# A change to a kernel

A Trainium2 kernel in Tile. Each change is traced through the code before it is run; then its result is given, and at the end why.

## The inputs

From the reference program:

~~~python
D_MODEL = 1024
BATCH = 1
SEQ = 256
DEPTH = 2
N_MIXERS = 2
N_POOL_LAYERS = (DEPTH + 1) // 2
N_MOBA_LAYERS = DEPTH // 2
POOL_WINDOWS = (2, 4, 8, 16)
N_POOL_GROUPS = len(POOL_WINDOWS)
POOL_GROUP = D_MODEL // N_POOL_GROUPS
HEAD_DIM = 64
N_HEADS = D_MODEL // HEAD_DIM
MOBA_BLOCK = 256
MOBA_TOPK = 3
Q_CHUNK = 128
NUM_BUCKETS = 32
MAX_DISTANCE = 1024
D_FF = 4 * D_MODEL
EPS = 1e-6
kernel_name = "hybrid_pool_moba_adaln_block"
_drawn_inputs = setup_inputs
def setup_inputs(seed: int = 0) -> dict:
    key = jax.random.key(seed)
    ks = jax.random.split(key, 16)
    f32 = jnp.float32
    D = D_MODEL
    nrm = lambda k, shape, s: jax.random.normal(k, shape, f32) * s
    return {
        "x": nrm(ks[0], (BATCH, SEQ, D), 1.0),
        "c": nrm(ks[1], (BATCH, D), 1.0),
        "rel_bias": nrm(ks[2], (NUM_BUCKETS, N_HEADS), 0.5),
        "w_mod": nrm(ks[3], (DEPTH, D, 6 * D), 0.5 * D ** -0.5),
        "b_mod": nrm(ks[4], (DEPTH, 6 * D), 0.02),
        "norm_mix": 1.0 + nrm(ks[5], (DEPTH, D), 0.02),
        "norm_mlp": 1.0 + nrm(ks[6], (DEPTH, D), 0.02),
        "w_pool": nrm(ks[7], (N_POOL_LAYERS, N_POOL_GROUPS, POOL_GROUP, POOL_GROUP), POOL_GROUP ** -0.5),
        "pool_scale": 1.0 + nrm(ks[8], (N_POOL_LAYERS, D), 0.05),
        "w_qkv": nrm(ks[9], (N_MOBA_LAYERS, D, 3 * D), D ** -0.5),
        "w_o": nrm(ks[10], (N_MOBA_LAYERS, D, D), D ** -0.5),
        "w_up": nrm(ks[11], (DEPTH, D, D_FF), D ** -0.5),
        "w_down": nrm(ks[12], (DEPTH, D_FF, D), D_FF ** -0.5),
        "norm_final": 1.0 + nrm(ks[13], (D,), 0.02),
    }
def setup_inputs(seed=0):
    import zlib
    import numpy as np
    out = dict(_drawn_inputs(seed))
    spreads = {}
    factors = {'norm_mix': 8.0,
     'norm_mlp': 4.482,
     'pool_scale': 4.186,
     'norm_final': 7.333,
     'rel_bias': 5.39}
    for name, (base, spread) in spreads.items():
        noise = np.random.default_rng([zlib.crc32(name.encode()), seed]).standard_normal(out[name].shape)
        drawn = base * np.exp(spread * noise) if base else spread * noise
        out[name] = __import__('jax').numpy.asarray(drawn.astype(out[name].dtype))
    for name, factor in factors.items():
        out[name] = (out[name] * factor).astype(out[name].dtype)
    return out
~~~

## The kernel

This version passes the check below.

~~~python
from collections import deque
from contextlib import ExitStack
import concourse.bass as bass
import concourse.tile as tile
from concourse import mybir
from concourse._compat import with_exitstack
F32 = mybir.dt.float32
F32R = mybir.dt.float32r
AF = mybir.ActivationFunctionType
ALU = mybir.AluOpType
AX = mybir.AxisListType
PSUM = bass.MemoryType.PSUM
P = 128
S = 256
D = 1024
KD = D // P
FF = 4 * D
KF = FF // P
H = 16
DH = 64
NP = H // 2
WINDOWS = (2, 4, 8, 16)
PAD = 8
EPS = 1e-6
NBUCKET = 32
REV = P - 1 + S
MASKED = -1e30
TPC = 16
HALF = TPC // 2
LO = S + 2
V_BMOD = 0
V_NMIX = V_BMOD + 2 * 6 * KD
V_NMLP = V_NMIX + 2 * KD
V_PSC = V_NMLP + 2 * KD
V_NF = V_PSC + KD
V_C = V_NF + KD
V_RC = V_C + KD
V_ID = V_RC + 4 * 16
V_ALL = V_ID + P
ON_PE = {(0, 0, 0), (0, 0, 1), (0, 4, 1), (0, 4, 2)}
G_UP0, G_UP1, G_QKV, G_WO = 6, 4, 4, 5
def k_major_first(ns, kt, g):
    return [(n, k) for k in range(kt) for n in ns[:g]] + [(n, k) for n in ns[g:] for k in range(kt)]
UP_ORDER = [k_major_first(list(range(KF)), KD, g) for g in (G_UP0, G_UP1)]
DN_ORDER = k_major_first(list(range(KD)), KF, 0)
QKV_SEQ = [(0, 0), (0, 1)]
for _p in range(1, NP):
    QKV_SEQ += [(_p, 0), (_p, 1), (_p - 1, 2)]
QKV_SEQ += [(NP - 1, 2)]
QKV_ORDER = k_major_first([3 * p + j for p, j in QKV_SEQ], KD, G_QKV)
WO_ORDER = k_major_first(list(range(KD)), KD, G_WO)
UP_STEPS = KF * KD // HALF
DN_STEPS = UP_STEPS
QKV_STEPS = 3 * NP * KD // HALF
WO_STEPS = KD * KD // HALF
STEP_DN0 = UP_STEPS
STEP_QKV = STEP_DN0 + DN_STEPS
STEP_WO = STEP_QKV + QKV_STEPS
STEP_UP1 = STEP_WO + WO_STEPS
STEP_DN1 = STEP_UP1 + UP_STEPS
N_STEPS = STEP_DN1 + DN_STEPS
def spread(first, last, n):
    return [first + (last - first) * i // n for i in range(n)]
LATE_MODS = [(i, m, j) for i, m in ((0, 5), (1, 1), (1, 0), (1, 2), (1, 4), (1, 3), (1, 5)) for j in range(4)]
LATE_STEPS = (
    spread(6, STEP_DN0, 14)
    + spread(STEP_DN0, STEP_QKV - 2, 24)
    + spread(STEP_QKV + 7, STEP_WO - 3, 10)
    + spread(STEP_UP1 + 8, STEP_DN1 - 2, 8)
)
AHEAD = 2
RAW_BUFS = 5
def load_order():
    order = []
    for j in range(4):
        order += [("m", 0, 1, j), ("m", 0, 0, j)]
    order.append(("p",))
    order += [("m", 0, 2, j) for j in range(4)]
    for j in range(4):
        order += [("m", 0, 4, j), ("m", 0, 3, j)]
        if j < 3:
            order.append(("w", j))
    late = 0
    for h in range(4, N_STEPS):
        while late < len(LATE_STEPS) and LATE_STEPS[late] <= h:
            if late % 2 == 0:
                order.append(("m",) + LATE_MODS[late // 2])
            late += 1
        if (h + AHEAD) % 2 == 0 and h + AHEAD < N_STEPS:
            order.append(("w", (h + AHEAD) // 2))
    return order
LOADS = load_order()
@with_exitstack
def tile_hybrid_pool_moba(
    ctx: ExitStack,
    tc: tile.TileContext,
    xT: bass.AP,
    c: bass.AP,
    small: bass.AP,
    rel_bias: bass.AP,
    w_mod: bass.AP,
    w_pool: bass.AP,
    w_all: bass.AP,
    onehot: bass.AP,
    out: bass.AP,
):
    nc = tc.nc
    const = ctx.enter_context(tc.tile_pool(name="const", bufs=1))
    raw_p = ctx.enter_context(tc.tile_pool(name="raw", bufs=RAW_BUFS))
    split_p = ctx.enter_context(tc.tile_pool(name="split", bufs=AHEAD + 1))
    xp = ctx.enter_context(tc.tile_pool(name="xp", bufs=1))
    act = ctx.enter_context(tc.tile_pool(name="act", bufs=1))
    tmp = ctx.enter_context(tc.tile_pool(name="tmp", bufs=2))
    dram = ctx.enter_context(tc.tile_pool(name="dram", bufs=1, space=bass.MemoryType.DRAM))
    ps = ctx.enter_context(tc.tile_pool(name="ps", bufs=8, space=PSUM))
    ctx.enter_context(tc.manual_schedule())
    def bank(name):
        return ps.tile([P, 512], F32, tag="ps", name=name)
    def al_tile(shape, name, dt=F32):
        return act.tile(shape, dt, tag="al", bufs=KF, name=name)
    def hl_tile(name):
        return act.tile([P, 2 * S + 4], F32R, tag="hl", bufs=KD, name=name)
    loaded = {}
    n_issued = [0]
    def issue():
        i = n_issued[0]
        if i == len(LOADS):
            return
        n_issued[0] += 1
        key = LOADS[i]
        src = {"m": lambda: w_mod[key[1], key[2] * 4 + key[3]], "p": lambda: w_pool[0], "w": lambda: w_all[key[1]]}
        t = raw_p.tile([P, TPC * P], F32, tag="raw", name="raw_" + "_".join(str(a) for a in key))
        nc.sync.dma_start(t, src[key[0]]())
        loaded[key] = t
    cb = const.tile([P, D], F32, name="cb")
    nc.scalar.dma_start(cb, bass.AP(tensor=c.tensor, offset=c.offset, ap=[[0, P], [1, D]]))
    vec = const.tile([P, V_ALL], F32, name="vec")
    nc.scalar.dma_start(vec, small)
    x = xp.tile([P, KD, S], F32, name="x")
    xs = [x[:, k] for k in range(KD)]
    for i in range(2):
        h = KD // 2
        nc.sync.dma_start(
            x[:, i * h : (i + 1) * h], xT[:, i * h * S : (i + 1) * h * S].rearrange("p (a b) -> p a b", a=h)
        )
    for _ in range(RAW_BUFS):
        issue()
    ident = vec[:, V_ID : V_ID + P]
    rc = vec[:, V_RC : V_RC + 64].rearrange("p (a b) -> p a b", a=4)
    ones = const.tile([P, 1], F32, name="ones")
    nc.vector.memset(ones, 1.0)
    epsc = const.tile([P, 1], F32, name="epsc")
    nc.vector.memset(epsc, EPS)
    warm = const.tile([P, 1], F32, name="warm")
    nc.scalar.activation(warm, ones, AF.Silu)
    cact = const.tile([P, D], F32, name="cact")
    nc.scalar.activation(cact, cb, AF.Silu)
    ccol = const.tile([P, KD], F32, name="ccol")
    nc.scalar.activation(ccol, vec[:, V_C : V_C + KD], AF.Silu)
    junk = cb
    rb = const.tile([NBUCKET, H], F32, name="rb")
    nc.gpsimd.dma_start(rb, rel_bias)
    oh = const.tile([NBUCKET, S], F32, name="oh")
    nc.gpsimd.dma_start(oh, onehot)
    brow = const.tile([H, REV], F32, name="brow")
    nc.gpsimd.memset(brow[:, : P - 1], MASKED)
    ready = deque()
    def split_half(raw, half, name):
        sl = slice(half * HALF * P, (half + 1) * HALF * P)
        hi = split_p.tile([P, HALF * P], F32R, tag="whi", name=f"{name}_hi")
        lo = split_p.tile([P, HALF * P], F32R, tag="wlo", name=f"{name}_lo")
        nc.scalar.copy(hi, raw[:, sl])
        nc.vector.tensor_sub(lo, raw[:, sl], hi.bitcast(F32))
        if half == 1:
            issue()
        return [(hi[:, t * P : (t + 1) * P], lo[:, t * P : (t + 1) * P]) for t in range(HALF)]
    def split(h):
        if h < N_STEPS:
            ready.extend(split_half(loaded["w", h // 2], h % 2, f"w{h}"))
    def mm_wide(b, w, hl, start, stop):
        hi, lo = w
        nc.tensor.matmul(b, hi, hl[:, : 2 * S], start=start, stop=False)
        nc.tensor.matmul(b[:, S:], lo, hl[:, :S], start=False, stop=stop)
    def mm_sum(dst, w, xh, xl, start, stop):
        hi, lo = w
        nc.tensor.matmul(dst, hi, xh, start=start, stop=False)
        nc.tensor.matmul(dst[:, :S], hi, xl, start=False, stop=False)
        nc.tensor.matmul(dst, lo, xh, start=False, stop=stop)
    mods = {(i, m): const.tile([P, KD], F32, name=f"mod{i}_{m}") for i in range(2) for m in range(6)}
    known = set()
    def mod_bias(layer, m, j):
        b0 = V_BMOD + (layer * 6 + m) * KD + 2 * j
        return vec[:, b0 : b0 + 2]
    def mod_dve(key, a):
        layer, m, j = key
        raw = loaded[("m",) + key].rearrange("p (a b) -> p a b", a=2)
        dst = mods[layer, m][:, 2 * j : 2 * j + 2]
        nc.vector.scalar_tensor_tensor(
            junk, raw[:, a], 1.0, cact, op0=ALU.mult, op1=ALU.mult, accum_out=dst[:, a : a + 1]
        )
        if a == 1:
            nc.vector.tensor_add(dst, dst, mod_bias(*key))
            known.add(key)
            issue()
    pm = {}
    def mod_pe(key):
        w = loaded[("m",) + key].rearrange("p (k n) -> p k n", k=KD)
        pm[key] = bank(f"pm{key[0]}_{key[1]}_{key[2]}")
        for a in range(2):
            for k in range(KD):
                nc.tensor.matmul(
                    pm[key][:, a : a + 1], w[:, k, a * P : (a + 1) * P], ccol[:, k : k + 1],
                    start=k == 0, stop=k == KD - 1,
                )
        issue()
    def mod(*key):
        if key in ON_PE:
            layer, m, j = key
            nc.vector.tensor_add(mods[layer, m][:, 2 * j : 2 * j + 2], pm[key][:, :2], mod_bias(*key))
            known.add(key)
            yield
        else:
            for a in range(2):
                mod_dve(key, a)
                yield
    def weave(*streams):
        streams = list(streams)
        while streams:
            for g in list(streams):
                try:
                    next(g)
                except StopIteration:
                    streams.remove(g)
    def gain(layer, m, v0, g, j0=0, j1=KD):
        assert all((layer, m, j) in known for j in range(j0 // 2, j1 // 2))
        v = v0 + layer * KD
        nc.vector.scalar_tensor_tensor(
            g[:, j0:j1], mods[layer, m][:, j0:j1], 1.0, vec[:, v + j0 : v + j1], op0=ALU.add, op1=ALU.mult
        )
    def modv(layer, m):
        assert all((layer, m, j) in known for j in range(4)), (layer, m)
        return mods[layer, m]
    class Rms:
        def __init__(self, name):
            self.name = name
            self.bank = None
            self.sq = {}
            self.acc = None
        def square(self, k):
            if k == 0:
                t = self.acc = xp.tile([P, S], F32, tag="ssq", bufs=1, name=f"{self.name}_acc")
            else:
                t = self.sq[k] = tmp.tile([P, S], F32, tag="sq", bufs=3, name=f"{self.name}_sq{k}")
            nc.scalar.activation(t, xs[k], AF.Square)
        def fold(self, k):
            if k > 0:
                nc.vector.tensor_add(self.acc, self.acc, self.sq.pop(k))
        def sums(self, sq, stop):
            first = self.bank is None
            if first:
                self.bank = bank(f"{self.name}_rms")
            for t in range(2):
                nc.tensor.matmul(
                    self.bank[:, t : t + 1], sq[:, t * P : (t + 1) * P], ones, start=first and t == 0, stop=stop,
                    skip_group_check=True,
                )
        def rstd(self):
            n = self.name
            s = tmp.tile([P, 2], F32, tag="s", name=f"{n}_s")
            nc.scalar.activation(s, self.bank[:, :2], AF.Sqrt, scale=1.0 / D, bias=epsc)
            v = tmp.tile([P, 2], F32, tag="v", name=f"{n}_v")
            nc.vector.tensor_scalar(v, self.bank[:, :2], -0.5 / D, -0.5 * EPS, op0=ALU.mult, op1=ALU.add)
            y = tmp.tile([P, 2], F32, tag="y", name=f"{n}_y")
            nc.vector.reciprocal(y, s)
            q = tmp.tile([P, 2], F32, tag="q", name=f"{n}_q")
            nc.vector.tensor_mul(q, y, y)
            nc.vector.tensor_mul(q, q, v)
            self.r = tmp.tile([P, 2], F32, tag="r", name=f"{n}_r")
            nc.vector.scalar_tensor_tensor(self.r, q, 1.5, y, op0=ALU.add, op1=ALU.mult)
        def spread(self):
            for t in range(2):
                nc.tensor.matmul(
                    self.bank[:, S + t * P : S + (t + 1) * P], self.r[:, t : t + 1].to_broadcast([P, P]), ident,
                    start=True, stop=True,
                )
            return self.bank[:, S : 2 * S]
        def to_sbuf(self):
            R = tmp.tile([P, S], F32, tag="R", name=f"{self.name}_R")
            nc.scalar.copy(R, self.bank[:, S : 2 * S])
            return R
    def scaled(k, R, name):
        t = al_tile([P, S], f"{name}_xr{k}")
        nc.vector.tensor_mul(t, xs[k], R)
        return t
    def modulated(name, k, xr, gs, sh, t):
        h = modulated_hi(name, k, xr, gs, sh, t)
        modulated_lo(h, t)
    def modulated_hi(name, k, xr, gs, sh, t):
        h = tmp.tile([P, S], F32, tag="h", bufs=3, name=f"{name}_h{k}")
        nc.scalar.activation(h, xr, AF.Identity, bias=sh[:, k : k + 1], scale=gs[:, k : k + 1])
        nc.scalar.copy(t[:, :S], h)
        return h
    def modulated_lo(h, t):
        nc.vector.tensor_sub(t[:, S : 2 * S], h, t[:, :S].bitcast(F32))
    def unnormed(name, k, gs):
        t = hl_tile(f"{name}_raw{k}")
        nc.scalar.activation(t[:, :S], xs[k], AF.Copy, scale=gs[:, k : k + 1])
        nc.vector.scalar_tensor_tensor(
            t[:, LO : LO + S], xs[k], gs[:, k : k + 1], t[:, :S].bitcast(F32), op0=ALU.mult, op1=ALU.subtract
        )
        return t
    def shift_columns(t, k, sh):
        nc.scalar.copy(t[:, S : S + 1], sh[:, k : k + 1])
        nc.vector.tensor_sub(t[:, S + 1 : LO], sh[:, k : k + 1], t[:, S : S + 1].bitcast(F32))
    def unnormed_out(b, R, name):
        u = tmp.tile([P, S], F32, tag="u", bufs=6, name=f"{name}_u")
        nc.vector.tensor_mul(u, b[:, :S], R)
        e = tmp.tile([P, 1], F32, tag="b", bufs=4, name=f"{name}_b")
        nc.vector.tensor_reduce(e, b[:, S:LO], axis=AX.X, op=ALU.add)
        return u, e
    def residual(b, k, gate):
        t = tmp.tile([P, S], F32, tag="rt", name="rt")
        nc.scalar.activation(t, b[:, S:], AF.Copy, scale=gate[:, k : k + 1])
        nc.vector.tensor_add(t, t, xs[k])
        nc.vector.scalar_tensor_tensor(xs[k], b[:, :S], gate[:, k : k + 1], t, op0=ALU.mult, op1=ALU.add)
    def residual_sum(src, k, gate):
        nc.vector.scalar_tensor_tensor(xs[k], src, gate[:, k : k + 1], xs[k], op0=ALU.mult, op1=ALU.add)
    rms = Rms("n0")
    sq = [al_tile([P, 2, S], f"n0_sq{i}") for i in range(4)]
    for i in range(4):
        nc.scalar.activation(sq[i], x[:, 2 * i : 2 * i + 2], AF.Square)
    nc.vector.tensor_add(sq[0], sq[0], sq[1])
    nc.vector.tensor_add(sq[2], sq[2], sq[3])
    nc.vector.tensor_add(sq[0], sq[0], sq[2])
    nc.vector.tensor_add(sq[0][:, 0], sq[0][:, 0], sq[0][:, 1])
    rms.sums(sq[0][:, 0], True)
    gs = const.tile([P, KD], F32, name="gs0_1")
    xr = [None] * KD
    pl = {}
    def norm0():
        rms.rstd()
        rms.spread()
        R = rms.to_sbuf()
        yield
        for k in range(KD):
            xr[k] = scaled(k, R, "n0")
    def pad_tile(name, clear):
        t = al_tile([P, 2, PAD + S], name)
        if clear:
            nc.gpsimd.memset(t[:, :, :PAD], 0.0)
        return t
    def mixer_in(g):
        w = WINDOWS[g]
        gain(0, 1, V_NMIX, gs, 2 * g, 2 * g + 2)
        sh = mods[0, 0]
        h = pad_tile(f"ph{g}", True)
        for a in range(2):
            k = 2 * g + a
            nc.scalar.activation(h[:, a, PAD:], xr[k], AF.Identity, bias=sh[:, k : k + 1], scale=gs[:, k : k + 1])
        yield
        cur, step = h, 1
        while step < w:
            nxt = pad_tile(f"win{g}_{step}", 2 * step < w)
            nc.vector.tensor_add(nxt[:, :, PAD:], cur[:, :, PAD:], cur[:, :, PAD - step : PAD + S - step])
            yield
            cur, step = nxt, 2 * step
        pd = al_tile([P, 2, S], f"pd{g}")
        nc.vector.scalar_tensor_tensor(
            pd, cur[:, :, PAD:], 1.0 / w, h[:, :, PAD:], op0=ALU.mult, op1=ALU.subtract
        )
        e = tmp.tile([P, 2, 16], F32, tag="pe", name=f"pe{g}")
        nc.vector.tensor_mul(
            e[:, :, : w - 1], cur[:, :, PAD : PAD + w - 1], rc[:, g : g + 1, : w - 1].to_broadcast([P, 2, w - 1])
        )
        nc.vector.tensor_sub(pd[:, :, : w - 1], e[:, :, : w - 1], h[:, :, PAD : PAD + w - 1])
        ph = al_tile([P, 2, S], f"plh{g}", F32R)
        nc.scalar.copy(ph, pd)
        yield
        pll = al_tile([P, 2, S], f"pll{g}", F32R)
        nc.vector.tensor_sub(pll, pd, ph.bitcast(F32))
        pl[g] = (ph, pll)
    def chain(*streams):
        for g in streams:
            yield from g
    wp = []
    def pool_weights(half):
        wp.extend(split_half(loaded["p",], half, f"wp{half}"))
        yield
    pools = {}
    def pool_products(g):
        b = bank(f"pool{g}")
        for n in range(2):
            for k in range(2):
                mm_sum(b[:, n * S : (n + 1) * S], wp[4 * g + 2 * n + k], pl[g][0][:, k], pl[g][1][:, k], k == 0, k == 1)
        pools[g] = b
    g1 = const.tile([P, KD], F32, name="g1p")
    def pool_out(g):
        cols = slice(2 * g, 2 * g + 2)
        nc.vector.tensor_mul(g1[:, cols], mods[0, 2][:, cols], vec[:, V_PSC + 2 * g : V_PSC + 2 * g + 2])
        for n in range(2):
            k = 2 * g + n
            residual_sum(pools[g][:, n * S : (n + 1) * S], k, g1)
            if k < KD - 1:
                rms.square(k)
            yield
        for n in range(2):
            k = 2 * g + n
            if k < KD - 1:
                rms.fold(k)
                yield
    weave(norm0(), mod(0, 1, 0))
    mod_pe((0, 0, 0))
    weave(mod(0, 1, 1))
    mod_pe((0, 0, 1))
    weave(mod(0, 0, 0))
    weave(mixer_in(0), mod(0, 1, 2))
    weave(mod(0, 0, 2))
    weave(mod(0, 0, 1))
    weave(mixer_in(1), mixer_in(2), mod(0, 1, 3))
    weave(mod(0, 0, 3))
    weave(mixer_in(3), pool_weights(0))
    weave(pool_weights(1), mod(0, 2, 0))
    for g in range(4):
        pool_products(g)
    rms = Rms("n1")
    weave(pool_out(0), mod(0, 2, 1))
    weave(pool_out(1), mod(0, 2, 2))
    weave(pool_out(2), mod(0, 2, 3))
    weave(pool_out(3))
    rms.square(KD - 1)
    rms.sums(rms.acc, False)
    rms.sums(rms.sq.pop(KD - 1), True)
    weave(mod(0, 4, 0))
    rms.rstd()
    rms.spread()
    R1 = rms.to_sbuf()
    hl = [None] * KD
    gs01 = const.tile([P, KD], F32, name="gs0_4")
    def mlp0_in(j):
        xr = [scaled(2 * j + a, R1, "n1") for a in range(2)]
        if j > 0:
            weave(mod(0, 3, j))
            weave(mod(0, 4, j))
        else:
            weave(mod(0, 3, j))
        gain(0, 4, V_NMLP, gs01, 2 * j, 2 * j + 2)
        for a in range(2):
            k = 2 * j + a
            hl[k] = hl_tile(f"h01_{k}")
            modulated("h01", k, xr[a], gs01, mods[0, 3], hl[k])
    now = [0]
    due = {}
    late = [0]
    def later(d, fn):
        due.setdefault(now[0] + d, []).append(fn)
    def late_mods(h):
        while late[0] < len(LATE_STEPS) and LATE_STEPS[late[0]] <= h:
            mod_dve(LATE_MODS[late[0] // 2], late[0] % 2)
            late[0] += 1
    def next_tile():
        t = now[0]
        todo = due.pop(t, [])
        while todo:
            for fn in todo:
                fn()
            todo = due.pop(t, [])
        if t % HALF == 0:
            h = t // HALF
            if h >= 4:
                late_mods(h)
                split(h + AHEAD)
        now[0] += 1
        return ready.popleft()
    def up(layer, hl, R):
        name = f"m{layer}u"
        g = (G_UP0, G_UP1)[layer]
        al = [None] * KF
        banks = {}
        def done(n):
            nm = f"{name}{n}"
            def join():
                b = None
                if R is None:
                    u = tmp.tile([P, S], F32, tag="u", bufs=6, name=f"{nm}_u")
                    nc.scalar.activation(u, banks[n][:, :S], AF.Relu)
                else:
                    u, b = unnormed_out(banks[n], R[0], nm)
                later(1, lambda: square(u, b))
            def square(u, b):
                if R is not None:
                    nc.scalar.activation(u, u, AF.Relu, bias=b)
                if n < g:
                    nc.vector.tensor_mul(u, u, u)
                else:
                    nc.scalar.activation(u, u, AF.Square)
                t = al_tile([P, 2 * S], f"{nm}_al", F32R)
                nc.scalar.copy(t[:, :S], u)
                later(HALF - 1, lambda: low(u, t))
            def low(u, t):
                nc.vector.tensor_sub(t[:, S:], u, t[:, :S].bitcast(F32))
                al[n] = t
            later(HALF * n if n < g else 0, join)
        for n, k in UP_ORDER[layer]:
            w = next_tile()
            if k == 0:
                banks[n] = bank(f"{name}{n}")
            t = hl[k]
            if R is None:
                mm_sum(banks[n][:, :S], w, t[:, :S], t[:, S : 2 * S], k == 0, k == KD - 1)
            else:
                mm_sum(banks[n][:, :LO], w, t[:, :LO], t[:, LO : LO + S], k == 0, k == KD - 1)
            if k == KD - 1:
                done(n)
        return al
    def matmul_out(banks, n, k, w, t, last_k, wide):
        if wide and n < KD - 1:
            mm_wide(banks[n], w, t, k == 0, k == last_k)
        else:
            mm_sum(banks[n][:, :S], w, t[:, :S], t[:, S:], k == 0, k == last_k)
    def tile_out(banks, n, gate, rms, after, wide, wait=0):
        if n < KD - 1:
            def res():
                if wide:
                    residual(banks[n], n, gate())
                else:
                    residual_sum(banks[n][:, :S], n, gate())
                later(2, lambda: (rms.square(n), after(n)))
                later(4, lambda: rms.fold(n))
            later(wait, res)
        else:
            residual_sum(banks[n][:, :S], n, gate())
            after(n)
            rms.square(n)
    def down(layer, al, rms, after):
        name = f"m{layer}d"
        banks = {}
        for n, k in DN_ORDER:
            w = next_tile()
            if k == 0:
                banks[n] = bank(f"{name}{n}")
            matmul_out(banks, n, k, w, al[k], KF - 1, True)
            if k == KF - 1:
                tile_out(banks, n, lambda: modv(layer, 5), rms, after, True)
    def norm_tail(rms, R):
        later(10, lambda: (rms.sums(rms.acc, False), rms.sums(rms.sq.pop(KD - 1), True)))
        later(11, rms.rstd)
        later(20, rms.spread)
        def keep():
            R[0] = rms.to_sbuf()
        later(20, keep)
    mlp0_in(0)
    split(0)
    split(1)
    later(12, lambda: (mod_pe((0, 4, 1)), mlp0_in(1), split(2)))
    later(16, lambda: split(3))
    later(24, lambda: (mod_pe((0, 4, 2)), mlp0_in(2), split(4)))
    later(32, lambda: (split(5), mlp0_in(3)))
    T = []
    def bias_row():
        pb = bank("pb")
        nc.tensor.matmul(pb[:H, :S], rb, oh, start=True, stop=True)
        nc.vector.tensor_copy(brow[:, P - 1 :], pb[:H, :S])
        bd = dram.tile([H, REV], F32, name="bd")
        nc.gpsimd.dma_start(bd, brow)
        def window(p):
            t = act.tile([P, 2, S], F32, tag="T", bufs=NP, name=f"T{p}")
            nc.sync.dma_start(
                t, bass.AP(tensor=bd.tensor, offset=bd.offset + 2 * p * REV, ap=[[1, P], [REV, 2], [1, S]])
            )
            T.append(t)
        for p in range(NP):
            later(32 + 12 * p, lambda p=p: window(p))
    later(100, bias_row)
    al = up(0, hl, None)
    raws = [None] * KD
    gs10 = const.tile([P, KD], F32, name="gs1_1")
    def before_qkv(n):
        if n == 0:
            gain(1, 1, V_NMIX, gs10)
        raws[n] = unnormed("h10", n, gs10)
        for k in range(n if n > KD - 3 else 0 if n == KD - 3 else KD, n + 1):
            shift_columns(raws[k], k, modv(1, 0))
    rms = Rms("n2")
    down(0, al, rms, before_qkv)
    R = [None]
    norm_tail(rms, R)
    class Pair:
        def __init__(self, p):
            self.p = p
            self.qk = None
            self.prob = []
        def dst(self, j):
            p = self.p
            if self.qk is None:
                self.qk = al_tile([P, 2, S], f"qk{p}")
            if j == 2:
                self.vT = tmp.tile([P, S], F32, tag="vT", name=f"vT{p}")
                return self.vT[:, ::-1]
            return self.qk[:, 0] if j == 0 else self.qk[:, 1, ::-1]
        def done(self, j, b):
            u, e = unnormed_out(b, R[0], f"qkv{self.p}_{j}")
            nc.scalar.activation(self.dst(j), u, AF.Identity, bias=e)
            if j == 1:
                later(10, self.scores)
            if j == 2:
                later(10, self.values)
        def scores(self):
            p = self.p
            self.sc = [bank(f"sc{p}_{e}") for e in range(2)]
            for t in range(2):
                n = (t + 1) * P
                for e in range(2):
                    rows = slice(e * DH, (e + 1) * DH)
                    nc.tensor.matmul(
                        self.sc[e][:, t * P : t * P + n], self.qk[rows, 0, t * P : (t + 1) * P],
                        self.qk[rows, 1, S - n :], start=True, stop=True,
                    )
            later(3, self.logits)
        def logits(self):
            p = self.p
            self.mx = []
            for t in range(2):
                n = (t + 1) * P
                L = al_tile([P, 2, n], f"L{p}_{t}")
                for e in range(2):
                    nc.vector.scalar_tensor_tensor(
                        L[:, e], self.sc[e][:, t * P : t * P + n], DH**-0.5, T[p][:, e, :n],
                        op0=ALU.mult, op1=ALU.add,
                    )
                mx = tmp.tile([P, 2], F32, tag="mx", bufs=4, name=f"mx{p}_{t}")
                nc.vector.tensor_reduce(mx, L, axis=AX.X, op=ALU.max, negate=True)
                self.mx.append(mx)
                self.prob.append(L)
            later(5, self.softmax)
        def softmax(self):
            p = self.p
            self.rs = []
            for t in range(2):
                L = self.prob[t]
                sm = tmp.tile([P, 2], F32, tag="sm", bufs=4, name=f"sm{p}_{t}")
                for e in range(2):
                    nc.scalar.activation(
                        L[:, e], L[:, e], AF.Exp, bias=self.mx[t][:, e : e + 1], accum_out=sm[:, e : e + 1]
                    )
                rs = tmp.tile([P, 2], F32, tag="rs", bufs=4, name=f"rs{p}_{t}")
                nc.vector.reciprocal(rs, sm)
                self.rs.append(rs)
            if p == NP - 1:
                nc.scalar.activation(warm, ones, AF.Sqrt)
            later(5, self.normalize)
        def normalize(self):
            for t in range(2):
                for e in range(2):
                    L = self.prob[t][:, e]
                    nc.scalar.activation(L, L, AF.Copy, scale=self.rs[t][:, e : e + 1])
            later(8, self.transposes)
        def transposes(self):
            p = self.p
            self.PT = []
            for e in range(2):
                pt = bank(f"pt{p}_{e}")
                for i, src in enumerate((self.prob[0][:, e, :], self.prob[1][:, e, P:], self.prob[1][:, e, :P])):
                    nc.tensor.transpose(pt[:, i * P : (i + 1) * P], src, ident)
                PT = al_tile([P, 3 * P], f"PT{p}_{e}")
                nc.scalar.copy(PT, pt[:, : 3 * P])
                self.PT.append(PT)
            self.have()
        def values(self):
            p = self.p
            pv = bank(f"pv{p}")
            for t in range(2):
                nc.tensor.transpose(pv[:, t * P : (t + 1) * P], self.vT[:, t * P : (t + 1) * P], ident)
            self.v = tmp.tile([P, 2, P], F32, tag="v2", name=f"v{p}")
            nc.scalar.copy(self.v.rearrange("p a b -> p (a b)"), pv[:, :S])
            self.have()
        def have(self):
            if hasattr(self, "v") and hasattr(self, "PT"):
                later(8, self.outputs)
        def outputs(self):
            p = self.p
            po = bank(f"po{p}")
            for e in range(2):
                cols = slice(e * DH, (e + 1) * DH)
                nc.tensor.matmul(po[cols, :S], self.v[:, 1, cols], self.PT[e][:, :S], start=True, stop=False)
                nc.tensor.matmul(po[cols, P:S], self.v[:, 0, cols], self.PT[e][:, S:], start=False, stop=True)
            def split_o():
                o = al_tile([P, 2 * S], f"ol{p}", F32R)
                nc.scalar.copy(o[:, :S], po[:, :S])
                nc.vector.tensor_sub(o[:, S:], po[:, :S], o[:, :S].bitcast(F32))
                ol[p] = o
            later(3, split_o)
    ol = [None] * NP
    pairs = [Pair(p) for p in range(NP)]
    banks = {}
    for i, (n, k) in enumerate(QKV_ORDER):
        w = next_tile()
        p, j = divmod(n, 3)
        if k == 0:
            banks[n] = bank(f"qkv{p}_{j}")
        t = raws[k]
        mm_sum(banks[n][:, :LO], w, t[:, :LO], t[:, LO : LO + S], k == 0, k == KD - 1)
        if k == KD - 1:
            later(4 * (i % G_QKV) if i < G_QKV * KD else 0, lambda p=p, j=j, b=banks[n]: pairs[p].done(j, b))
    raws = [None] * KD
    gs11 = const.tile([P, KD], F32, name="gs1_4")
    def before_mlp1(n):
        if n == 0:
            gain(1, 4, V_NMLP, gs11)
        raws[n] = unnormed("h11", n, gs11)
        shift_columns(raws[n], n, modv(1, 3))
    rms = Rms("n3")
    banks = {}
    for n, k in WO_ORDER:
        w = next_tile()
        if k == 0:
            banks[n] = bank(f"wo{n}")
        matmul_out(banks, n, k, w, ol[k], KD - 1, False)
        if k == KD - 1:
            tile_out(banks, n, lambda: modv(1, 2), rms, before_mlp1, False, 3 * n if n < G_WO else 0)
    R = [None]
    norm_tail(rms, R)
    al = up(1, raws, R)
    rms = Rms("nf")
    down(1, al, rms, lambda n: None)
    rms.sums(rms.acc, False)
    rms.sums(rms.sq.pop(KD - 1), True)
    rms.rstd()
    pr = rms.spread()
    for k in range(KD):
        y = al_tile([P, S], f"y{k}")
        nc.vector.scalar_tensor_tensor(
            y, xs[k], vec[:, V_NF + k : V_NF + k + 1], pr, op0=ALU.mult, op1=ALU.mult
        )
        nc.sync.dma_start(out[:, k * S : (k + 1) * S], y)
def kernel(x, c, rel_bias, w_mod, b_mod, norm_mix, norm_mlp, w_pool, pool_scale,
           w_qkv, w_o, w_up, w_down, norm_final):
    import numpy as np
    import concourse.bacc as bacc
    from concourse.bass_utils import run_bass_kernel_spmd
    asf = lambda a: np.ascontiguousarray(np.asarray(a))
    def cols(v):
        v = asf(v).reshape(-1, P)
        return v.T
    def chunks(t):
        n = t.shape[0] // TPC
        return asf(t.reshape(n, TPC, P, P).transpose(0, 2, 1, 3).reshape(n, P, TPC * P))
    def tiles(w):
        kt, nt = w.shape[0] // P, w.shape[1] // P
        return w.reshape(kt, P, nt, P).transpose(2, 0, 1, 3)
    x, w_mod, w_pool, w_qkv, w_o, w_up, w_down = (
        asf(a) for a in (x, w_mod, w_pool, w_qkv, w_o, w_up, w_down)
    )
    by_row = w_mod.transpose(0, 2, 1).reshape(2, 24, 2, P, D).transpose(0, 1, 3, 2, 4).reshape(2, 24, P, 2 * D)
    by_col = w_mod.reshape(2, KD, P, 24, 2 * P).transpose(0, 3, 2, 1, 4).reshape(2, 24, P, 2 * D)
    wm = asf(by_row)
    for i, m, j in sorted(ON_PE):
        wm[i, 4 * m + j] = by_col[i, 4 * m + j]
    wp = np.concatenate([tiles(w_pool[0, g]).reshape(-1, P, P) for g in range(4)])
    def ordered(w, order):
        t = tiles(w)
        return chunks(np.stack([t[n, k] for n, k in order]))
    wqkv = w_qkv[0].reshape(D, 3, NP, P).transpose(0, 2, 1, 3).reshape(D, 3 * D)
    w_all = np.concatenate(
        [ordered(w_up[0], UP_ORDER[0]), ordered(w_down[0], DN_ORDER), ordered(wqkv, QKV_ORDER),
         ordered(w_o[0], WO_ORDER), ordered(w_up[1], UP_ORDER[1]), ordered(w_down[1], DN_ORDER)]
    )
    dist = np.arange(S)
    edges = [int(np.ceil(2.0 ** (4 + 3 * j / 8) - 1e-9)) for j in range(16)]
    bucket = np.array([d if d < 16 else 15 + sum(d >= e for e in edges) for d in dist])
    onehot = (bucket[None, :] == np.arange(NBUCKET)[:, None]).astype(np.float32)
    rcount = np.zeros((P, 4, 16), np.float32)
    for g, w in enumerate(WINDOWS):
        rcount[:, g, :] = 1.0 / np.minimum(np.arange(16) + 1, w).astype(np.float32)
    small = np.concatenate(
        [cols(b_mod), cols(norm_mix), cols(norm_mlp), cols(pool_scale), cols(norm_final), cols(c),
         rcount.reshape(P, 64), np.eye(P, dtype=np.float32)],
        axis=1,
    )
    arrays = {
        "xT": asf(x[0].T.reshape(KD, P, S).transpose(1, 0, 2).reshape(P, KD * S)),
        "c": asf(c),
        "small": asf(small),
        "rel_bias": asf(rel_bias),
        "w_mod": wm,
        "w_pool": chunks(wp),
        "w_all": w_all,
        "onehot": onehot,
    }
    nc = bacc.Bacc("TRN2", target_bir_lowering=False, num_devices=1)
    args = [
        nc.dram_tensor(f"in_{n}", a.shape, mybir.dt.from_np(a.dtype), kind="ExternalInput").ap()
        for n, a in arrays.items()
    ]
    o = nc.dram_tensor("out_0", (P, KD * S), F32, kind="ExternalOutput").ap()
    with tile.TileContext(nc) as tc:
        tile_hybrid_pool_moba(tc, *args, o)
    r = run_bass_kernel_spmd(nc, [{f"in_{n}": a for n, a in arrays.items()}], core_ids=[0])
    got = r.results[0]["out_0"]
    return asf(got.reshape(P, KD, S).transpose(1, 0, 2).reshape(D, S).T.reshape(1, S, D))
~~~

## The check

Each version is built for the chip and then run in the instruction-level simulator with its race detector on. The run must end, and the outputs must be finite and agree with the reference within bounds. A version can fail by a data race, a semaphore race, a deadlock, NaN or inf, wrong values, a read of memory that it has not written, or a refusal by the build. The simulator fills memory that was never written with NaN and refuses most reads of bytes that still belong to an earlier tile. Tile gives a tile its slot at its first write; tiles of one tag take their slots in the order in which the code first writes them, while other ready work may be reordered; a deadlock over slots is found when the kernel is built.

## Change 1, to the kernel above

~~~diff
--- before.py
+++ after.py
@@ -38,7 +38,7 @@
 V_ID = V_RC + 4 * 16
 V_ALL = V_ID + P
 ON_PE = {(0, 0, 0), (0, 0, 1), (0, 4, 1), (0, 4, 2)}
-G_UP0, G_UP1, G_QKV, G_WO = 6, 4, 4, 5
+G_UP0, G_UP1, G_QKV, G_WO = 6, 4, 4, 3
 def k_major_first(ns, kt, g):
     return [(n, k) for k in range(kt) for n in ns[:g]] + [(n, k) for n in ns[g:] for k in range(kt)]
 UP_ORDER = [k_major_first(list(range(KF)), KD, g) for g in (G_UP0, G_UP1)]
@@ -68,7 +68,7 @@
     + spread(STEP_QKV + 7, STEP_WO - 3, 10)
     + spread(STEP_UP1 + 8, STEP_DN1 - 2, 8)
 )
-AHEAD = 2
+AHEAD = 3
 RAW_BUFS = 5
 def load_order():
     order = []
@@ -78,15 +78,14 @@
     order += [("m", 0, 2, j) for j in range(4)]
     for j in range(4):
         order += [("m", 0, 4, j), ("m", 0, 3, j)]
-        if j < 3:
-            order.append(("w", j))
+        order.append(("w", j))
     late = 0
     for h in range(4, N_STEPS):
         while late < len(LATE_STEPS) and LATE_STEPS[late] <= h:
             if late % 2 == 0:
                 order.append(("m",) + LATE_MODS[late // 2])
             late += 1
-        if (h + AHEAD) % 2 == 0 and h + AHEAD < N_STEPS:
+        if h + AHEAD > 6 and (h + AHEAD) % 2 == 0 and h + AHEAD < N_STEPS:
             order.append(("w", (h + AHEAD) // 2))
     return order
 LOADS = load_order()
@@ -132,8 +131,9 @@
         t = raw_p.tile([P, TPC * P], F32, tag="raw", name="raw_" + "_".join(str(a) for a in key))
         nc.sync.dma_start(t, src[key[0]]())
         loaded[key] = t
-    cb = const.tile([P, D], F32, name="cb")
-    nc.scalar.dma_start(cb, bass.AP(tensor=c.tensor, offset=c.offset, ap=[[0, P], [1, D]]))
+    cb = [act.tile([P, D // 2], F32, tag="T", bufs=NP, name=f"cb{i}") for i in range(2)]
+    for i in range(2):
+        nc.scalar.dma_start(cb[i], bass.AP(tensor=c.tensor, offset=c.offset + i * D // 2, ap=[[0, P], [1, D // 2]]))
     vec = const.tile([P, V_ALL], F32, name="vec")
     nc.scalar.dma_start(vec, small)
     x = xp.tile([P, KD, S], F32, name="x")
@@ -154,10 +154,10 @@
     warm = const.tile([P, 1], F32, name="warm")
     nc.scalar.activation(warm, ones, AF.Silu)
     cact = const.tile([P, D], F32, name="cact")
-    nc.scalar.activation(cact, cb, AF.Silu)
+    for i in range(2):
+        nc.scalar.activation(cact[:, i * D // 2 : (i + 1) * D // 2], cb[i], AF.Silu)
     ccol = const.tile([P, KD], F32, name="ccol")
     nc.scalar.activation(ccol, vec[:, V_C : V_C + KD], AF.Silu)
-    junk = cb
     rb = const.tile([NBUCKET, H], F32, name="rb")
     nc.gpsimd.dma_start(rb, rel_bias)
     oh = const.tile([NBUCKET, S], F32, name="oh")
@@ -196,7 +196,7 @@
         raw = loaded[("m",) + key].rearrange("p (a b) -> p a b", a=2)
         dst = mods[layer, m][:, 2 * j : 2 * j + 2]
         nc.vector.scalar_tensor_tensor(
-            junk, raw[:, a], 1.0, cact, op0=ALU.mult, op1=ALU.mult, accum_out=dst[:, a : a + 1]
+            raw[:, a], raw[:, a], 1.0, cact, op0=ALU.mult, op1=ALU.mult, accum_out=dst[:, a : a + 1]
         )
         if a == 1:
             nc.vector.tensor_add(dst, dst, mod_bias(*key))
@@ -296,7 +296,7 @@
         h = modulated_hi(name, k, xr, gs, sh, t)
         modulated_lo(h, t)
     def modulated_hi(name, k, xr, gs, sh, t):
-        h = tmp.tile([P, S], F32, tag="h", bufs=3, name=f"{name}_h{k}")
+        h = tmp.tile([P, S], F32, tag="h", bufs=2, name=f"{name}_h{k}")
         nc.scalar.activation(h, xr, AF.Identity, bias=sh[:, k : k + 1], scale=gs[:, k : k + 1])
         nc.scalar.copy(t[:, :S], h)
         return h
@@ -313,7 +313,7 @@
         nc.scalar.copy(t[:, S : S + 1], sh[:, k : k + 1])
         nc.vector.tensor_sub(t[:, S + 1 : LO], sh[:, k : k + 1], t[:, S : S + 1].bitcast(F32))
     def unnormed_out(b, R, name):
-        u = tmp.tile([P, S], F32, tag="u", bufs=6, name=f"{name}_u")
+        u = tmp.tile([P, S], F32, tag="u", bufs=5, name=f"{name}_u")
         nc.vector.tensor_mul(u, b[:, :S], R)
         e = tmp.tile([P, 1], F32, tag="b", bufs=4, name=f"{name}_b")
         nc.vector.tensor_reduce(e, b[:, S:LO], axis=AX.X, op=ALU.add)
@@ -481,7 +481,7 @@
             def join():
                 b = None
                 if R is None:
-                    u = tmp.tile([P, S], F32, tag="u", bufs=6, name=f"{nm}_u")
+                    u = tmp.tile([P, S], F32, tag="u", bufs=5, name=f"{nm}_u")
                     nc.scalar.activation(u, banks[n][:, :S], AF.Relu)
                 else:
                     u, b = unnormed_out(banks[n], R[0], nm)
@@ -554,7 +554,8 @@
     later(12, lambda: (mod_pe((0, 4, 1)), mlp0_in(1), split(2)))
     later(16, lambda: split(3))
     later(24, lambda: (mod_pe((0, 4, 2)), mlp0_in(2), split(4)))
-    later(32, lambda: (split(5), mlp0_in(3)))
+    later(28, lambda: split(5))
+    later(32, lambda: (mlp0_in(3), split(6)))
     T = []
     def bias_row():
         pb = bank("pb")
@@ -588,7 +589,7 @@
         def __init__(self, p):
             self.p = p
             self.qk = None
-            self.prob = []
+            self.mx, self.sm, self.rs, self.PT, self.v = {}, {}, {}, {}, None
         def dst(self, j):
             p = self.p
             if self.qk is None:
@@ -601,9 +602,9 @@
             u, e = unnormed_out(b, R[0], f"qkv{self.p}_{j}")
             nc.scalar.activation(self.dst(j), u, AF.Identity, bias=e)
             if j == 1:
-                later(10, self.scores)
+                later(8, self.scores)
             if j == 2:
-                later(10, self.values)
+                later(8, self.values)
         def scores(self):
             p = self.p
             self.sc = [bank(f"sc{p}_{e}") for e in range(2)]
@@ -615,55 +616,45 @@
                         self.sc[e][:, t * P : t * P + n], self.qk[rows, 0, t * P : (t + 1) * P],
                         self.qk[rows, 1, S - n :], start=True, stop=True,
                     )
-            later(3, self.logits)
-        def logits(self):
+            self.prob = [al_tile([P, 2, (t + 1) * P], f"L{p}_{t}") for t in range(2)]
+            for i, (t, e) in enumerate(((0, 0), (0, 1), (1, 0), (1, 1))):
+                later(2 + i, lambda t=t, e=e: self.logits(t, e))
+                later(7 + i, lambda t=t, e=e: self.exp(t, e))
+                later(12 + i, lambda t=t, e=e: self.normalize(t, e))
+            later(18, lambda: self.transposes(0))
+            later(19, lambda: self.transposes(1))
+        def logits(self, t, e):
+            n = (t + 1) * P
+            L = self.prob[t]
+            nc.vector.scalar_tensor_tensor(
+                L[:, e], self.sc[e][:, t * P : t * P + n], DH**-0.5, T[self.p][:, e, :n], op0=ALU.mult, op1=ALU.add
+            )
+            if e == 1:
+                self.mx[t] = tmp.tile([P, 2], F32, tag="mx", bufs=4, name=f"mx{self.p}_{t}")
+                nc.vector.tensor_reduce(self.mx[t], L, axis=AX.X, op=ALU.max, negate=True)
+        def exp(self, t, e):
+            L = self.prob[t]
+            if e == 0:
+                self.sm[t] = tmp.tile([P, 2], F32, tag="sm", bufs=4, name=f"sm{self.p}_{t}")
+            nc.scalar.activation(
+                L[:, e], L[:, e], AF.Exp, bias=self.mx[t][:, e : e + 1], accum_out=self.sm[t][:, e : e + 1]
+            )
+            if e == 1:
+                self.rs[t] = tmp.tile([P, 2], F32, tag="rs", bufs=4, name=f"rs{self.p}_{t}")
+                nc.vector.reciprocal(self.rs[t], self.sm[t])
+            if self.p == NP - 1 and t + e == 2:
+                nc.scalar.activation(warm, ones, AF.Sqrt)
+        def normalize(self, t, e):
+            L = self.prob[t][:, e]
+            nc.scalar.activation(L, L, AF.Copy, scale=self.rs[t][:, e : e + 1])
+        def transposes(self, e):
             p = self.p
-            self.mx = []
-            for t in range(2):
-                n = (t + 1) * P
-                L = al_tile([P, 2, n], f"L{p}_{t}")
-                for e in range(2):
-                    nc.vector.scalar_tensor_tensor(
-                        L[:, e], self.sc[e][:, t * P : t * P + n], DH**-0.5, T[p][:, e, :n],
-                        op0=ALU.mult, op1=ALU.add,
-                    )
-                mx = tmp.tile([P, 2], F32, tag="mx", bufs=4, name=f"mx{p}_{t}")
-                nc.vector.tensor_reduce(mx, L, axis=AX.X, op=ALU.max, negate=True)
-                self.mx.append(mx)
-                self.prob.append(L)
-            later(5, self.softmax)
-        def softmax(self):
-            p = self.p
-            self.rs = []
-            for t in range(2):
-                L = self.prob[t]
-                sm = tmp.tile([P, 2], F32, tag="sm", bufs=4, name=f"sm{p}_{t}")
-                for e in range(2):
-                    nc.scalar.activation(
-                        L[:, e], L[:, e], AF.Exp, bias=self.mx[t][:, e : e + 1], accum_out=sm[:, e : e + 1]
-                    )
-                rs = tmp.tile([P, 2], F32, tag="rs", bufs=4, name=f"rs{p}_{t}")
-                nc.vector.reciprocal(rs, sm)
-                self.rs.append(rs)
-            if p == NP - 1:
-                nc.scalar.activation(warm, ones, AF.Sqrt)
-            later(5, self.normalize)
-        def normalize(self):
-            for t in range(2):
-                for e in range(2):
-                    L = self.prob[t][:, e]
-                    nc.scalar.activation(L, L, AF.Copy, scale=self.rs[t][:, e : e + 1])
-            later(8, self.transposes)
-        def transposes(self):
-            p = self.p
-            self.PT = []
-            for e in range(2):
-                pt = bank(f"pt{p}_{e}")
-                for i, src in enumerate((self.prob[0][:, e, :], self.prob[1][:, e, P:], self.prob[1][:, e, :P])):
-                    nc.tensor.transpose(pt[:, i * P : (i + 1) * P], src, ident)
-                PT = al_tile([P, 3 * P], f"PT{p}_{e}")
-                nc.scalar.copy(PT, pt[:, : 3 * P])
-                self.PT.append(PT)
+            pt = bank(f"pt{p}_{e}")
+            for i, src in enumerate((self.prob[0][:, e, :], self.prob[1][:, e, P:], self.prob[1][:, e, :P])):
+                nc.tensor.transpose(pt[:, i * P : (i + 1) * P], src, ident)
+            PT = al_tile([P, 3 * P], f"PT{p}_{e}")
+            later(1, lambda: nc.scalar.copy(PT, pt[:, : 3 * P]))
+            self.PT[e] = PT
             self.have()
         def values(self):
             p = self.p
@@ -671,11 +662,11 @@
             for t in range(2):
                 nc.tensor.transpose(pv[:, t * P : (t + 1) * P], self.vT[:, t * P : (t + 1) * P], ident)
             self.v = tmp.tile([P, 2, P], F32, tag="v2", name=f"v{p}")
-            nc.scalar.copy(self.v.rearrange("p a b -> p (a b)"), pv[:, :S])
+            later(1, lambda: nc.scalar.copy(self.v.rearrange("p a b -> p (a b)"), pv[:, :S]))
             self.have()
         def have(self):
-            if hasattr(self, "v") and hasattr(self, "PT"):
-                later(8, self.outputs)
+            if self.v is not None and len(self.PT) == 2:
+                later(7, self.outputs)
         def outputs(self):
             p = self.p
             po = bank(f"po{p}")
@@ -686,9 +677,9 @@
             def split_o():
                 o = al_tile([P, 2 * S], f"ol{p}", F32R)
                 nc.scalar.copy(o[:, :S], po[:, :S])
-                nc.vector.tensor_sub(o[:, S:], po[:, :S], o[:, :S].bitcast(F32))
+                later(2, lambda: nc.vector.tensor_sub(o[:, S:], po[:, :S], o[:, :S].bitcast(F32)))
                 ol[p] = o
-            later(3, split_o)
+            later(2, split_o)
     ol = [None] * NP
     pairs = [Pair(p) for p in range(NP)]
     banks = {}
~~~

### Trace

1. The hunks, in order.
 - `G_WO` 5 → 3: changes `WO_ORDER`, the host packing and `tile_out` waits.
 - `AHEAD` 2 → 3: `split_p` gets 4 buffers for `whi` and `wlo`.
 - `load_order`: `w3` joins the head, and a guard is added.
 - `cb`: two half tiles in tag `T`, with `cact` filled in two pieces.
 - `mod_dve`: output goes in place over `raw[:, a]`.
 - `h` 3 → 2 buffers, `u` 6 → 5 buffers.
 - Start-up: `split(5)` at 28, `split(6)` at 32.
 - `Pair`: scores and values delay 10 → 8; logits, exp and normalize cut into pieces; `PT` and `v` copies deferred by 1; outputs delay 8 → 7; `split_o` delay 3 → 2, with its subtraction deferred by 2 more.

2. Space, bytes per partition.
 - const: vec 1376, three small tiles 96, cact 4096, ccol 32, rb 64, oh 1024, brow 1536, mods 384, five gains 160, giving 8768.
 - raw 40960; split 4·2·4096 = 32768; xp 9216.
 - act: 32·2112 = 67584, plus hl 8·2080 = 16640, plus T 16384, giving 100608.
 - tmp: sq 3072, five small tags 320, R 2048, h 2048, u 5120, b 128, rt 2048, pe 256, vT 2048, mx/sm/rs 384, v2 2048, giving 19520.
 - The sum is 211840. The Trainium skill's SBUF page leaves about 208 KiB usable, so about 1,000 bytes remain.

3. Are loads and splits in step? List positions: `w0`=15, `w1`=18, `w2`=21, (4,3)=22, (3,3)=23, `w3`=24. From h=4, `h + AHEAD` is at least 7, so the guard never blocks and `w4` comes first at h=5, position 25. At `split(6)` (t=32) tiles 0–23 are consumed, so 29 loads are issued and `w3` is present. In the same `next_tile`, h=4 then runs `split(7)`. At h=5 `split(8)` reads `w4`, and 30 loads are issued. A middle trip, h=6: (0,5,0) is at position 26, issued. Each later trip has at most one open mod and one open weight tile, under 5 buffers.

4. Can the four split slots block? wp0 and wp1 take two, splits 0 and 1 the others. Split 4 (t=24) replaces step 0, finished at t=7. Split 6 (t=32) replaces step 2, last used at t=23. Split 7 replaces step 3, last used at t=31, already emitted. In steady state `split(h+3)` at 8h replaces step h−1, last used at 8h−1. The final call is bounded by `if h < N_STEPS`. `ready` never empties: 16 tiles at start, then 24, 32, 40, 48 by t=12, 16, 24, 28.

5. `cb` in tag `T`: each half is 512 floats = 2048 B, the same as a `T` tile. Both are read by the two Silu activations, which fill `cact[:, 0:512]` and `[512:1024]`. The windows come from about t=132, long after the release.

6. In place `mod_dve`: input and output are the same pattern with equal offsets and fp32, and each half is read once. `mod_pe` reads other raw tiles. The next load into that slot follows the tile's release.

7. `h` with 2 buffers: `modulated_lo` is emitted directly after the copy, so at most one is open in code order. `u` with 5: joins of the k-major group at 43+9n and of the others at 56, 64, 72, each alive for 8 steps. That is about three live, and a low at 64 is queued before the join at 64.

8. Pair timing, first pair. (0,1) ends at t=541 with wait 4, so done runs at 546, scores at 554, logits 556–559, exp 561–564, normalize 566–569, transposes 572 and 573. Max for t=0 is emitted at 557 before exp at 561; reciprocal for t=1 at 564 before normalize at 568. The `PT` copies are at 573 and 574. (0,2) is index 4, done at 552, values at 560, copy 561. Outputs are at 573+7 = 580, after both copies.

9. Last pair. (7,1) is sequence index 21, ending at t = 512+168+7 = 687, so `done` is at 688 and scores at 696. Transposes are at 714 and 715. (7,2) is index 23, ending at 703, done at 704, values at 712. At 715 `len(self.PT) == 2` and `v` is set, so `later(7, self.outputs)` gives 722. `later(2, split_o)` gives 724: the tile is made, `o[:, :S]` is written and `ol[p] = o` is set. `later(2, lambda: nc.vector.tensor_sub(o[:, S:], ...))` gives 726.

10. When does WO first need `ol[7]`? The output projection starts at t=704. With `G_WO` = 3, trip k covers t = 704+3k to 704+3k+2: k=0 is 704–706, k=6 is 722–724, k=7 is 725–727. `ol[6]`: values at 704, outputs 711, split 713, low 715, before 722. For `ol[7]`, n=0 is at t=725. `matmul_out` calls `mm_sum(banks[n][:, :S], w, t[:, :S], t[:, S:], ...)`, and its second matmul reads `o[:, S:]`. The subtraction that writes it is emitted only inside `next_tile` of t=726. `next_tile` at 725 pops `due[725]`, which lacks it. The high half exists and `ol[7]` is not None, so the Python trace does not stop. With the old group of 5 the first use would have been at 704+35 = 739.

11. Does dependency tracking repair it? A read emitted before its write has no producer to wait for; the later subtraction becomes a write after the read. So the n=0 matmul takes whatever the `al` slot holds. Over 32 slots the earlier phases have used all of them (32 `al` tiles of `up(0)`), so the upper 1024 bytes still belong to an earlier tile. n=1 at 726 reads properly.

12. Remaining places. WO banks: wo0–wo2, then pv7, pt7 twice and po7 come to 7 at most. wo3 starts at 728, after po7's last read at 726. Residuals run at 726, 730, 734, then 736; squares at +2 and folds at +4 keep at most two or so `sq` tiles of three. Mods (1,2), (1,4), (1,3) are known by step 85. The deferred copies bind their local `pt`, `PT`, `pv` correctly.

13. Weighing. Space, loads, slots and banks close. The only fault is at t=725, one step ahead of the deferred low half of `ol[7]`, and it holds on every schedule since the emission order is fixed. No deadlock or race precedes it. The forecast is a refused read of bytes that the new tile has not written and that still carry another tile's data.

Verdict before the run: it reads memory that it has not written, or goes out of bounds (chance of passing: 3 in 100).

### Result

The version read memory that it had not written, or went out of bounds.

~~~text
RuntimeError: Attempt to read data for sbuf tensor ol7_4101 (id: 670) accessed memory that's potentially conflicting with
  - m0u17_al_1289 (line 119, id: 244)
  - PT2_1_3228 (line 119, id: 525)
~~~

## Trying a fix

Step 10 of the trace found this: `ol7` is read by `t[:, S:]` at t=725, before its low half is written at 726. The message's `m0u17_al` and `PT2_1` are earlier `al` tiles, as step 11 expects. The subtraction must come by 725.

~~~diff
--- before.py
+++ after.py
@@ -678,5 +678,5 @@
                 o = al_tile([P, 2 * S], f"ol{p}", F32R)
                 nc.scalar.copy(o[:, :S], po[:, :S])
-                later(2, lambda: nc.vector.tensor_sub(o[:, S:], po[:, :S], o[:, :S].bitcast(F32)))
+                later(1, lambda: nc.vector.tensor_sub(o[:, S:], po[:, :S], o[:, :S].bitcast(F32)))
                 ol[p] = o
             later(2, split_o)
~~~

With `later(1, ...)` the last subtraction is due at t=725, and `next_tile` runs it before it returns the weight for the first product on `ol[7]`. Tile then sees the write first and makes that product wait. Pair 6 finishes its low half at 714, ahead of 722. No tile or byte is added, and `po7` is released one trip earlier. The remaining risk is a second fault, such as wrong values, hidden behind the first refusal. Chance of passing: 89 in 100.

The patched version passed the check.

The run confirms the cure in the simulator (the patched version was not run on a chip). The subtraction is emitted one tile sooner, which gives up one tile of its deferral and keeps `G_WO` at 3. The forecast's "one trip earlier" holds only if a trip is one tile: 726 and 725 both lie in what step 10 calls trip k=7, and `po7` is read last one tile earlier. `later(1, split_o)` would also give 725, but was not run.

## Why change 1 failed

A write orders a later read only if the code emits it first: a read traced before its write has no producer to wait for. Before the change `split_o` subtracted at once, and a group of 5 put the first read of `ol[7]` at 704+35 = 739. A chip would multiply stale bytes as the low half, since nothing orders the matmul after the subtraction.

The trace in hindsight. The forecast before the run of the change was right, by the right cause. Steps 9 to 11 decided it, and their times hold on recounting, as does the total of 211840 bytes. The message fits step 11: `PT2_1` is 1536 bytes long and `m0u17_al` 2048, so each reaches into the slot's bytes from 1024 up, where the low half of `ol7` lies. The patched version shows that the space, loads and slots of steps 2 to 7, which the patch leaves alone, build and run. Step 7's "about three live" was a loose count, but nothing rests on it.

To carry over. Where a change defers part of a tile's writes by a count of steps or brings its first reader forward, compute the last producer's emission step and the first reader's, and see that the write is emitted first for every item; here the last item is the tightest. A handle that is set before the deferred half is written can hide a late write.
